# A change to a kernel

A Trainium2 kernel in Tile. Each change is traced through the code before it is run; then its result is given, and at the end why.

## The inputs

From the reference program:

~~~python
D_MODEL = 1024
BATCH = 1
SEQ = 256
DEPTH = 1
CHUNK = 64
N_MEM = 256
N_BRANCH = 4
MIX_W = D_MODEL // 2
CONV_WIDTH = 31
GLA_H = 4
GLA_DK = MIX_W // (2 * GLA_H)
GLA_DV = MIX_W // GLA_H
GLA_LOWRANK = 16
GLA_TAU = 16.0
SB_DH = 64
SB_H = MIX_W // SB_DH
SB_BLOCK = 128
LRU_BLOCKS = 8
LRU_BW = MIX_W // LRU_BLOCKS
LRU_CONV = 4
LRU_C = 8.0
MEM_H = 4
MEM_DH = D_MODEL // MEM_H
N_EXPERTS = 32
TOP_K = 4
MOE_FF = D_MODEL
SWIGLU_LIMIT = 7.0
SWIGLU_ALPHA = 1.702
MOE_BLOCK = 128
LN_EPS = 1e-5
DEEPNORM_ALPHA = (2 * DEPTH) ** 0.25
DEEPNORM_BETA = (8 * DEPTH) ** -0.25
IN_SIZES = (MIX_W, MIX_W,
            GLA_H * GLA_DK, GLA_H * GLA_DK, GLA_H * GLA_DV, GLA_H * GLA_DV, GLA_LOWRANK,
            SB_H * SB_DH, SB_H * SB_DH, SB_H * SB_DH,
            MIX_W, MIX_W,
            N_BRANCH * D_MODEL)
IN_COLS = sum(IN_SIZES)
SPLIT_POINTS = tuple(int(v) for v in np.cumsum(IN_SIZES)[:-1])
kernel_name = "hybrid_streaming_encoder_deepnorm_moe"
~~~

The reference program's inputs, by name, type and shape:

~~~text
x: float32 [1, 256, 1024]
mem: float32 [1, 256, 1024]
ln0_g: float32 [1024]
ln0_b: float32 [1024]
w_in: float32 [1, 1024, 9232]
b_in: float32 [1, 9232]
conv_a_w: float32 [1, 31, 512]
conv_a_b: float32 [1, 512]
ln_a_g: float32 [1, 512]
ln_a_b: float32 [1, 512]
gla_wa2: float32 [1, 16, 256]
gla_ba: float32 [1, 256]
gla_norm_g: float32 [1, 128]
conv_d_w: float32 [1, 4, 512]
conv_d_b: float32 [1, 512]
lru_wa: float32 [1, 8, 64, 64]
lru_ba: float32 [1, 512]
lru_wx: float32 [1, 8, 64, 64]
lru_bx: float32 [1, 512]
lru_lambda: float32 [1, 512]
w_branch: float32 [1, 4, 512, 1024]
w_out: float32 [1, 1024, 1024]
b_out: float32 [1, 1024]
ln1_g: float32 [1, 1024]
ln1_b: float32 [1, 1024]
ca_wq: float32 [1, 1024, 1024]
ca_wk: float32 [1, 1024, 1024]
ca_wv: float32 [1, 1024, 1024]
ca_wo: float32 [1, 1024, 1024]
ln2_g: float32 [1, 1024]
ln2_b: float32 [1, 1024]
router_w: float32 [1, 1024, 32]
router_b: float32 [1, 32]
moe_w1: float32 [1, 32, 1024, 2048]
moe_b1: float32 [1, 32, 2048]
moe_w2: float32 [1, 32, 1024, 1024]
moe_b2: float32 [1, 32, 1024]
ln3_g: float32 [1, 1024]
ln3_b: float32 [1, 1024]
~~~

## The kernel

This version passes the check below. Parts that the changes do not touch are left out, as marked.

~~~python
from contextlib import ExitStack
import concourse.bass as bass
import concourse.tile as tile
from concourse import mybir
from concourse._compat import with_exitstack
F32 = mybir.dt.float32
F32R = mybir.dt.float32r
BF16 = mybir.dt.bfloat16
I32 = mybir.dt.int32
AF = mybir.ActivationFunctionType
ALU = mybir.AluOpType
AX = mybir.AxisListType
ET = mybir.EngineType
PSUM = bass.MemoryType.PSUM
P = 128
D = 1024
T = 256
NT = 2
KD = 8
NE = 32
CAP = 64
NWT = 17
NEARLY = 4
POOL_PART = 5
JOIN = 4
EPS = 1e-5
ALPHA = 2.0 ** 0.25
GATE_ALPHA = 1.702
LIMIT = 7.0
NEG = -1.0e30
BIG = 1024.0
_COLS = {}
# ... lines 33 to 38 left out
NCOL = _n
@with_exitstack
def hybrid_layer_kernel(ctx: ExitStack, tc: tile.TileContext, t, dbg=None):
    nc = tc.nc
    V, A, G, PE, S = nc.vector, nc.scalar, nc.gpsimd, nc.tensor, nc.sync
    ctx.enter_context(tc.manual_schedule())
    def dump(name, ap):
        if dbg and name in dbg:
            S.dma_start(dbg[name], ap)
    xrow = t["x"].rearrange("b (n p) d -> p (b n) d", p=P)
    cp = ctx.enter_context(tc.tile_pool(name="consts", bufs=1))
    slots = {}
    def open_ring(names, **kw):
        pool = ctx.enter_context(tc.tile_pool(name="ring_" + names[0], bufs=1, reuse_waits="tile", **kw))
        slots.update((n, pool) for n in names)
    def slot(where, shape, name, dt=F32):
        return slots[where].tile(shape, dt, tag=where, name=name)
    open_ring(["m", "raw0", "raw1", "hi0", "hi1", "hi2", "lo0", "lo1", "lo2"])
    pre = ctx.enter_context(ExitStack())
    pmm = pre.enter_context(tc.tile_pool(name="pmm", bufs=2, space=PSUM, reuse_waits="tile"))
    pax = pre.enter_context(tc.tile_pool(name="pax", bufs=2, space=PSUM, reuse_waits="tile"))
    pzs = ExitStack()
    pz = pzs.enter_context(tc.tile_pool(name="pz", bufs=4, space=PSUM, side="right", reuse_waits="tile"))
    br = pre.enter_context(ExitStack())
    bp = br.enter_context(tc.tile_pool(name="branch", bufs=1))
    xs = ctx.enter_context(ExitStack())
    xp = xs.enter_context(tc.tile_pool(name="xp", bufs=1, side="right"))
    xt = [xp.tile([P, D], F32, tag="xt", bufs=2, name=f"xt{i}") for i in range(NT)]
    for i in range(NT):
        S.dma_start(xt[i], xrow[:, i, :])
    cols = cp.tile([P, NCOL], F32, name="cols")
    def col(name, j=0, rows=P):
        o = _COLS[name] + j
        return cols[:rows, o:o + 1]
    def bias_col(c):
        return col("b0", c // P) if c < 2560 else col("b1", (c - 2576) // P)
    ident = cp.tile([P, P], F32, name="ident")
# ... lines 76 to 78 left out
    eps = cp.tile([P, 1], F32, name="eps")
    G.memset(eps, EPS)
    def aggr(pool, st, tag):
        mv = pool.tile([P, 2], F32, tag=tag + "mv", name=tag + "mv", bufs=2)
        V.bn_aggr(mv, st)
        rstd = pool.tile([P, 1], F32, tag=tag + "rs", name=tag + "rs", bufs=2)
        A.activation(rstd, mv[:, 1:2], AF.Sqrt, bias=eps)
        return mv[:, 0:1], rstd
    def norm(x, mean, rstd):
        V.reciprocal(rstd, rstd)
        V.tensor_scalar(x, x, mean, rstd, ALU.subtract, ALU.mult)
    def split(src, hi, lo):
        A.copy(hi, src)
        V.tensor_tensor(lo, src, hi.bitcast(F32), ALU.subtract)
    def mm3(out, wa, xa, ks, first=True, last=True):
        (wh, wl), (xh, xl) = wa, xa
        for i in ks:
            PE.matmul(out, wh(i), xh(i), start=first and i == ks[0], stop=False)
        for i in ks:
            PE.matmul(out, wh(i), xl(i), start=False, stop=False)
        for i in ks:
            PE.matmul(out, wl(i), xh(i), start=False, stop=last and i == ks[-1])
    class Unit:
        def __init__(self, src, k, c, run):
            self.src, self.k, self.c, self.run = src, k, c, run
            self.i = len(queue)
        def load(self):
            where = "m" if self.i == 2 else f"raw{(self.i - (self.i > 2)) % 2}"
            self.raw = slot(where, [P, self.k * self.c], "w_f")
            S.dma_start(self.raw, self.src)
        def split(self):
            hi = slot(f"hi{self.i % 3}", [P, self.k * self.c], "w_hi", F32R)
            lo = slot(f"lo{self.i % 3}", [P, self.k * self.c], "w_lo", F32R)
            n = self.k * self.c * POOL_PART // 16
            if self.i == 0:
                A.copy(hi[:, :D], self.raw[:, :D])
                V.tensor_copy(hi[:, D:], self.raw[:, D:])
                n = 2 * D
            else:
                A.copy(hi, self.raw)
            if n:
                G.tensor_tensor(lo[:, :n], self.raw[:, :n], hi.bitcast(F32)[:, :n], ALU.subtract)
            if n < self.k * self.c:
                V.tensor_tensor(lo[:, n:], self.raw[:, n:], hi.bitcast(F32)[:, n:], ALU.subtract)
            self.w = tuple(a.rearrange("p (k c) -> p k c", k=self.k) for a in (hi, lo))
    queue = []
    chains, conv, heavy = [], [None], []
    def advance():
        for c in sorted(chains, key=lambda c: c is conv[0]):
            if c is conv[0] and heavy:
                heavy.pop()
                continue
            try:
                next(c)
            except StopIteration:
                chains.remove(c)
    def finish(c):
        while c in chains:
            advance()
    st_ = {"load": 0, "split": 0, "done": 0}
    def prime(nl, ns):
        while st_["load"] < min(nl, len(queue)):
            queue[st_["load"]].load()
            st_["load"] += 1
        while st_["split"] < min(ns, len(queue)):
            queue[st_["split"]].split()
            st_["split"] += 1
    def step(n=1):
        for _ in range(n):
            i = st_["done"]
            prime(i + 3, i + 2)
            advance()
            prime(i + 4, i + 3)
            r = queue[i].run(queue[i].w)
            next(r)
            advance()
            for _ in r:
                pass
            st_["done"] += 1
    def cm(ps, j, w, x, k, off=0):
        sl = slice(off + j * P, off + (j + 1) * P)
        mm3(ps[:, j, :], (lambda i: w[0][:, i, sl], lambda i: w[1][:, i, sl]),
            (lambda i: x[0][:, i, :], lambda i: x[1][:, i, :]), range(k))
    def tm(ps, n, w, x, k):
        sl = slice(n * P, (n + 1) * P)
        mm3(ps[:, n, :], (lambda i: x[0][:, i, sl], lambda i: x[1][:, i, sl]),
            (lambda i: w[0][:, i, :], lambda i: w[1][:, i, :]), range(k))
    pms, pmi = [(pz, "z")], [0]
    def psum():
        pool, tag = pms[pmi[0] % len(pms)]
        pmi[0] += 1
        return pool.tile([P, 2, T], F32, tag=tag, name="ps_mm")
    def to_cm(xn, n, dst, g, b, alloc=None):
        for q in range(2):
            ps = alloc() if alloc else pax.tile([P, 4, P], F32, tag="ax", name="ps_tr")
# ... lines 174 to 184 left out
    hT = bp.tile([P, KD, T], F32R, name="hT_lo")
    hTh = bp.tile([P, KD, T], F32R, name="hT_hi")
    hx = (hTh, hT)
    def unit_in(q, f, token_major=False):
        def run(w):
            ps = psum()
            for j in range(2):
                (tm if token_major else cm)(ps, j, w, hx, KD)
                if j == 0:
                    yield
            f(ps)
        queue.append(Unit(wi[q], KD, 256, run))
# ... lines 197 to 199 left out
    held = {}
    def eva_v(q):
        def f(ps):
            held["v", q] = ps
        return f
    def eva_g(q):
        def f(ps):
            sg = ttile(ap, 512, "a_sg").rearrange("p (b t) -> p b t", b=2)
            for j in range(2):
                c = 2 * q + j
                A.activation(sg[:, j, :], ps[:, j, :], AF.Sigmoid, bias=bias_col(512 + c * P))
                V.scalar_tensor_tensor(u[:, c, 30:286], held["v", q][:, j, :], bias_col(c * P), sg[:, j, :], ALU.add, ALU.mult)
        return f
    def ttile(pool, n, tag, bufs=None, dt=F32):
        return pool.tile([P, n], dt, tag=tag, name=tag, bufs=bufs)
    def b4(a):
        return a.rearrange("p (b t) -> p b t", b=4)
    def b2_(a):
        return a.rearrange("p (b t) -> p b t", b=2)
    hTf = xp.tile([P, KD, T], F32, name="hT_f")
    sts = [xp.tile([P, 2, 6], F32, name=f"st0{n}") for n in range(NT)]
# ... lines 221 to 226 left out
    warm = xp.tile([P, 1], F32, name="warm")
# ... lines 228 to 238 left out
    to_cm(xt[1], 1, hTf, "ln0g", "ln0b", lambda: pz.tile([P, 4, P], F32, tag="z", name="ps_tr"))
# ... lines 240 to 246 left out
    bb = bp.tile([P, 2, 512], F32, name="bb")
    ones = bp.tile([P, P], F32, name="ones")
    G.memset(ones, 1.0 / 512.0)
    nones = bp.tile([P, P], F32, name="nones")
    G.memset(nones, -1.0)
    ntri = bp.tile([P, P], F32, name="ntri")
    G.affine_select(out=ntri, in_=nones, compare_op=ALU.is_ge, fill=0.0, base=0, pattern=[[-1, P]],
                    channel_multiplier=1)
    identb = bp.tile([P, P], BF16, name="identb")
    G.tensor_copy(identb, ident)
    zmask = bp.tile([P, 3, P], BF16, name="zmask")
# ... lines 258 to 261 left out
    cmaskf = bp.tile([P, P], F32, name="cmaskf")
# ... lines 263 to 266 left out
    cmask = bp.tile([P, P], I32, name="cmask")
    G.tensor_copy(cmask, cmaskf)
    rst = bp.tile([P, 512], F32, name="rst")
    G.memset(rst, 1.0)
    G.memset(rst.rearrange("p (c s) -> p c s", s=64)[:, :, 0:1], 0.0)
    wlr = bp.tile([P, KD * 16], F32, name="wlr")
    wlr_lo = bp.tile([P, KD * 16], F32R, name="wlr_lo")
    wlr_hi = bp.tile([P, KD * 16], F32R, name="wlr_hi")
    wa2 = bp.tile([16, 256], F32, name="wa2")
    lru = bp.tile([P, 2, 4, 64], F32, name="lru")
    def small_loads():
        S.dma_start(wlr, t["w_lr"])
        S.dma_start(wa2, t["gla_wa2"])
        S.dma_start(bb[:, 0, :], t["b_in"][0:1, 1536:2048].to_broadcast([P, 512]))
        S.dma_start(bb[:, 1, :], t["b_in"][0:1, 3600:4112].to_broadcast([P, 512]))
        for m in range(2):
            for par in range(2):
                S.dma_start(lru[par * 64:(par + 1) * 64, m], t[("lru_wa", "lru_wx")[m]].rearrange("(j q) c d -> q c j d", q=2)[par])
    ap = br.enter_context(tc.tile_pool(name="br_a", bufs=1))
# ... lines 286 to 288 left out
    def ysplit(n, src):
        yh[n] = ap.tile([P, 4, T], F32R, tag="yhi", bufs=2, name=f"yh{n}")
        yl[n] = ap.tile([P, 4, T], F32R, tag="ylo", bufs=2, name=f"yl{n}")
        split(src, yh[n], yl[n])
    taps_per_step = 2
    def chain_conv():
        n = 0
        for c in range(4):
            for j in range(31):
                if j == 0:
                    V.tensor_scalar(ca[:, c, :], u[:, c, 0:T], col("caw", c), col("cab", c), ALU.mult, ALU.add)
                else:
                    V.scalar_tensor_tensor(ca[:, c, :], u[:, c, j:j + T], col("caw", 4 * j + c), ca[:, c, :],
                                           ALU.mult, ALU.add)
                n += 1
                if n % taps_per_step == 0:
                    yield
    def chain_a():
        sq = b4(ttile(ap, 4 * T, "u", dt=F32))
        ps_m = pax.tile([P, T], F32, tag="ax", name="ps_am")
# ... lines 309 to 314 left out
        ps_m = pax.tile([P, T], F32, tag="ax", name="ps_av")
# ... lines 316 to 333 left out
    tcp = xc_.enter_context(tc.tile_pool(name="br_c", bufs=1, reuse_waits="tile"))
    qc, kc = b4(ttile(tcp, 4 * T, "qc")), b4(ttile(tcp, 4 * T, "kc"))
    vc = ttile(tcp, 1024, "vc").rearrange("p (n c) -> p n c", n=NT)
    def ec_q(q):
        def f(ps):
            for j in range(2):
                V.tensor_scalar(qc[:, 2 * q + j, :], ps[:, j, :], bias_col(2576 + q * 256 + j * P), 0.125, ALU.add, ALU.mult)
        return f
    def ec_k(q):
        def f(ps):
            for j in range(2):
                A.activation(kc[:, 2 * q + j, :], ps[:, j, :], AF.Identity, bias=bias_col(3088 + q * 256 + j * P))
        return f
    def ec_v(q):
        def f(ps):
            V.tensor_tensor(vc[:, :, q * 256:(q + 1) * 256], ps,
                            bb[:, 1:2, q * 256:(q + 1) * 256].to_broadcast([P, 2, 256]), ALU.add)
        return f
    zm = zmask.rearrange("p a b -> p (a b)")
    def chain_c():
        yh[2] = ap.tile([P, 4, T], F32R, tag="yhi", bufs=2, name="yh2")
        yl[2] = ap.tile([P, 4, T], F32R, tag="ylo", bufs=2, name="yl2")
        prev = None
        for hp in range(5):
            args, sps = [], []
            if hp < 4:
                for par in range(2):
                    rows = slice(par * 64, par * 64 + 64)
                    arg = pz.tile([P, 384], F32, tag="z", name="ps_z")
# ... lines 363 to 390 left out
            if prev is not None:
                ps = pax.tile([P, T], F32, tag="ax", name="ps_yc")
# ... lines 393 to 401 left out
    tb = xs.enter_context(tc.tile_pool(name="br_b", bufs=1, side="right", reuse_waits="tile"))
    b16, e1, e2, e3 = (ttile(tb, 512, n) for n in ("b16", "e1", "e2", "e3"))
    qd, ki, ke = (b2_(ttile(tb, 512, n)) for n in ("qd", "ki", "ke"))
    vb = ttile(tb, 1024, "vb").rearrange("p (n c) -> p n c", n=NT)
    sil = b4(ttile(tb, 4 * T, "sil"))
    def chain_b0():
# ... lines 408 to 412 left out
        ps_l = pax.tile([16, T], F32, tag="ax", name="ps_lr")
        mm3(ps_l, (lambda i: lrh[:, i, :], lambda i: lrl[:, i, :]), (lambda i: hTh[:, i, :], lambda i: hT[:, i, :]), range(KD))
        lr = tb.tile([16, T], F32, tag="lr", name="lr")
# ... lines 416 to 418 left out
        ps_x = pax.tile([P, 2, T], F32, tag="ax", name="ps_ga")
        for j in range(2):
            PE.matmul(ps_x[:, j, :], wa2[:, j * P:(j + 1) * P], lr, start=True, stop=True)
        for j in range(2):
            sl = slice(j * T, (j + 1) * T)
            V.tensor_scalar(e1[:, sl], ps_x[:, j, :], col("gba", j), 0.0, ALU.add, ALU.min)
            A.activation(e2[:, sl], ps_x[:, j, :], AF.Abs, bias=col("gba", j))
        A.activation(e2, e2, AF.Exp, scale=-1.0)
        A.activation(e2, e2, AF.Ln, bias=1.0)
        yield
        yield
        V.tensor_tensor(e1, e1, e2, ALU.subtract)
        V.tensor_tensor_scan(b16, rst, e1, 0.0, ALU.mult, ALU.add)
        b3 = b16.rearrange("p (c s) -> p c s", s=64)
        V.tensor_tensor(e3.rearrange("p (c s) -> p c s", s=64), b3[:, :, 63:64].to_broadcast([P, 8, 64]), b3, ALU.subtract)
        A.activation(e1, b16, AF.Exp, scale=1.0 / 16.0)
        A.activation(e2, b16, AF.Exp, scale=-1.0 / 16.0)
        A.activation(e3, e3, AF.Exp, scale=1.0 / 16.0)
    def eb_q(ps):
        for j in range(2):
            V.scalar_tensor_tensor(qd[:, j, :], ps[:, j, :], bias_col(1024 + j * P), e1[:, j * T:(j + 1) * T], ALU.add, ALU.mult)
        chains.append(chain_b())
    def eb_k(ps):
        for j in range(2):
            V.scalar_tensor_tensor(ki[:, j, :], ps[:, j, :], bias_col(1280 + j * P), e2[:, j * T:(j + 1) * T], ALU.add, ALU.mult)
            V.scalar_tensor_tensor(ke[:, j, :], ps[:, j, :], bias_col(1280 + j * P), e3[:, j * T:(j + 1) * T], ALU.add, ALU.mult)
    def eb_v(q):
        def f(ps):
            V.tensor_tensor(vb[:, :, q * 256:(q + 1) * 256], ps,
                            bb[:, 0:1, q * 256:(q + 1) * 256].to_broadcast([P, 2, 256]), ALU.add)
        return f
    def eb_r(q):
        def f(ps):
            for j in range(2):
                c = 2 * q + j
                A.activation(sil[:, c, :], ps[:, j, :], AF.Sigmoid, bias=bias_col(2048 + c * P))
            for j in range(2):
                c = 2 * q + j
                V.scalar_tensor_tensor(sil[:, c, :], ps[:, j, :], bias_col(2048 + c * P), sil[:, c, :], ALU.add, ALU.mult)
        return f
    sil_ready = []
    def chain_b():
# ... lines 461 to 464 left out
        for par in range(2):
            ps = pax.tile([P, 4, P], F32, tag="ax", name="ps_st")
# ... lines 467 to 477 left out
        ps = pax.tile([P, 4, P], F32, tag="ax", name="ps_ke")
# ... lines 479 to 484 left out
        stt = ttile(tb, 6 * P, "state").rearrange("p (c j v) -> p c j v", c=3, j=2)
        e1c = e1.rearrange("p (j c s) -> p j c s", j=2, c=4)
        for c in range(3):
            ps = pax.tile([P, 2, P], F32, tag="ax", name="ps_kv")
# ... lines 489 to 500 left out
        for n in range(NT):
            for par in range(2):
                hr = slice(par * 64, par * 64 + 64)
                ps = pax.tile([P, 2, P], F32, tag="ax", name="ps_o")
# ... lines 505 to 544 left out
    td = xs.enter_context(tc.tile_pool(name="br_d", bufs=1, side="right", reuse_waits="tile"))
    xd = td.tile([P, 4, 260], F32, name="xd")
# ... lines 547 to 549 left out
    def ed_x(q):
        def f(ps):
            for j in range(2):
                A.activation(xd[:, 2 * q + j, 3:259], ps[:, j, :], AF.Identity, bias=bias_col(4112 + q * 256 + j * P))
        return f
    def ed_g(q):
        def f(ps):
            for j in range(2):
                A.activation(gl[:, 2 * q + j, :], ps[:, j, :], AF.Gelu_apprx_tanh, bias=bias_col(4624 + q * 256 + j * P))
            if q == 1:
                gl_ready.append(1)
        return f
    gl_ready = []
    def chain_d():
# ... lines 564 to 586 left out
        yield
        while len(chains_c_done) < 2:
            yield
            yield
        t2 = xd2.enter_context(tc.tile_pool(name="br_d2", bufs=1, reuse_waits="tile"))
# ... lines 592 to 638 left out
    def unit_gate(n, q):
        def run(w):
            ps = psum()
            cm(ps, 0, w, hx, KD)
            yield
            cm(ps, 1, w, hx, KD)
            g = ap.tile([P, 2, T], F32, tag="gate", name="gate", bufs=4)
            gates[n, q] = g
            for j in range(2):
                A.activation(g[:, j, :], ps[:, j, :], AF.Sigmoid, bias=bias_col(5136 + n * D + q * 256 + j * P))
        queue.append(Unit(wi[20 + 4 * n + q], KD, 256, run))
# ... lines 650 to 692 left out
    NMIX = len(queue)
    def until(n):
        step(n - st_["done"])
# ... lines 696 to 714 left out
    pm4 = pm4s.enter_context(tc.tile_pool(name="pm4", bufs=4, space=PSUM, side="right", reuse_waits="tile"))
# ... lines 716 to 721 left out
    xs.close()
    open_ring(["x0", "x1", "f", "h"], side="right")
    small = ExitStack()
    p3 = small.enter_context(tc.tile_pool(name="p3", bufs=1, side="right", reuse_waits="tile"))
    def bcast(name):
        o = p3.tile([P, D], F32, tag="bcast", name="bc_" + name, bufs=4)
        S.dma_start(o, t[name].rearrange("(o d) -> o d", o=1).to_broadcast([P, D]))
        return o
    mf = slot("f", [P, KD, T], "memT_f")
    mTh, mTl = (slot(x, [P, KD, T], "memT_" + x, F32R) for x in ("x0", "x1"))
    mx = (mTh, mTl)
    h = slot("h", [P, NT, D], "h")
    st1 = [p3.tile([P, 4, 6], F32, tag="st", bufs=4, name=f"st1{n}") for n in range(NT)]
    def chain_mem():
        S.dma_start(mf, t["memT"])
        S.dma_start(h, xrow)
        g0, b0, bo = bcast("ln0_g"), bcast("ln0_b"), bcast("b_out")
        for q in range(4):
            yield
            yield
            sl = slice(2 * q, 2 * q + 2)
            split(mf[:, sl, :], mTh[:, sl, :], mTl[:, sl, :])
            if q < 2:
                V.tensor_scalar(h[:, q, :], h[:, q, :], *mr0[q], ALU.subtract, ALU.mult)
                G.tensor_tensor(h[:, q, :], h[:, q, :], g0, ALU.mult)
            else:
                G.tensor_tensor(h[:, q - 2, :], h[:, q - 2, :], b0, ALU.add)
        yield
        for n in range(NT):
            yield
            V.scalar_tensor_tensor(h[:, n, :], h[:, n, :], ALPHA, bo, ALU.mult, ALU.add)
    def unit_k(q):
        def run(w):
            ps = psum()
            cm(ps, 0, w, mx, KD)
            yield
            cm(ps, 1, w, mx, KD)
            A.copy(kT[:, 2 * q:2 * q + 2, :], ps)
        queue.append(Unit(t["ca_wk"][q], KD, 256, run))
    def unit_out(q):
        def run(w):
            sl = slice(q * 256, (q + 1) * 256)
            ps = psum()
            tm(ps, 0, w, merged_x, KD)
            yield
            tm(ps, 1, w, merged_x, KD)
            for n in range(NT):
                V.tensor_tensor(h[:, n, sl], h[:, n, sl], ps[:, n, :], ALU.add)
                V.bn_stats(st1[n][:, q, :], h[:, n, sl])
        queue.append(Unit(t["w_out"][q], KD, 256, run))
    def unit_q(q):
        def run(w):
            ps = psum()
            cm(ps, 0, w, h1x, KD)
            yield
            cm(ps, 1, w, h1x, KD)
            A.activation(qT[:, 2 * q:2 * q + 2, :], ps, AF.Copy, scale=0.0625)
            chains.append(chain_att(q))
        queue.append(Unit(t["ca_wq"][q], KD, 256, run))
    def unit_v(q):
        def run(w):
            ps = psum()
            tm(ps, 0, w, mx, KD)
            yield
            tm(ps, 1, w, mx, KD)
            V.tensor_copy(vm[:, :, q * 256:(q + 1) * 256], ps)
            v_done.append(q)
        queue.append(Unit(t["ca_wv"][q], KD, 256, run))
    def half(ps, n, w, ks, first, last):
        sl = slice(n * P, (n + 1) * P)
        mm3(ps, (lambda i: oT[0][:, i, sl], lambda i: oT[1][:, i, sl]),
            (lambda i: w[0][:, i, :], lambda i: w[1][:, i, :]), ks, first, last)
    def eva_o(q, n, ps):
        sl = slice(q * 256, (q + 1) * 256)
        V.scalar_tensor_tensor(h[:, n, sl], h[:, n, sl], ALPHA, ps, ALU.mult, ALU.add)
        V.bn_stats(st2[n][:, q, :], h[:, n, sl])
    def unit_o(q):
        def run(w):
            ps = [psum()[:, 0, :] for _ in range(NT)]
            if q == 0:
                half(ps[0], 0, w, range(6), True, False)
                yield
                half(ps[1], 1, w, range(6), True, False)
                for n in range(NT):
                    half(ps[n], n, w, range(6, 8), False, True)
                    eva_o(q, n, ps[n])
            elif q == 1:
                for n in range(NT):
                    half(ps[n], n, w, range(8), True, True)
                    eva_o(q, n, ps[n])
                    if n == 0:
                        yield
            elif q == 2:
                w2 = (w, queue[st_["done"] + 1].w)
                pss = (ps, [psum()[:, 0, :] for _ in range(NT)])
                for n in range(NT):
                    for i in range(2):
                        half(pss[i][n], n, w2[i], range(8), True, True)
                        eva_o(2 + i, n, pss[i][n])
                        if n == 1 and i == 0:
                            ln2_in(0)
                    if n == 0:
                        ln2_norm(0)
                        yield
            else:
                yield
        queue.append(Unit(t["ca_wo"][q], KD, 256, run))
    unit_k(0)
    for q in range(4):
        unit_out(q)
    for q in range(1, 4):
        unit_k(q)
    for q in range(4):
        unit_q(q)
    for q in range(4):
        unit_v(q)
    for q in range(4):
        unit_o(q)
    chains.append(chain_a())
    chains.append(chain_mem())
    until(NMIX)
    assert not chains, chains
    dump("merged", merged)
    br.close()
    open_ring(["k", "v", "ah", "al", "e1", "e2", "b"])
    rt = ctx.enter_context(tc.tile_pool(name="routing", bufs=1, reuse_waits="tile"))
    merged_x = (slot("ah", [P, KD, T], "merged_hi", F32R), slot("al", [P, KD, T], "merged_lo", F32R))
    for q in range(4):
        sl = slice(2 * q, 2 * q + 2)
        split(merged[:, sl, :], merged_x[0][:, sl, :], merged_x[1][:, sl, :])
    kT = slot("k", [P, KD, T], "kT")
    vm = slot("v", [P, NT, D], "vm")
    ring = ["e1", "e2", "f", "x0", "x1", "k", "m", "raw0", "raw1", "hi1", "lo1", "hi2", "lo2", "hi0", "lo0", "ah", "al", "b"]
    ring_order = ring + (ring[:JOIN] + ["v"] + ring[JOIN:]) * (12 * NE // len(ring))
    stream = []
    for e in range(NE + 1):
        if e < NE:
            stream += [(0, e, k) for k in range(KD)]
        if e != 1:
            stream += [(1, max(e - 1, 0), k) for k in range(KD // 2)]
    w1, w2 = [[] for _ in range(NE)], [[] for _ in range(NE)]
    loaded = [0]
    def load_experts(n):
        while loaded[0] < min(n, len(stream)):
            where = ring_order[loaded[0]]
            which, e, k = stream[loaded[0]]
            loaded[0] += 1
            if which == 0:
                w = slot(where, [P, 2 * D], "w1")
                S.dma_start(w, t["moe_w1"][e, k * P:(k + 1) * P, :])
                w1[e].append(w)
            else:
                w = slot(where, [P, 2, D], "w2")
                S.dma_start(w, t["moe_w2"][e, k * 256:(k + 1) * 256, :].rearrange("(j p) c -> p j c", p=P))
                w2[e].append(w)
    misc = slot("b", [P, 2 * D], "misc")
    rw = misc[:, 0:KD * NE].rearrange("p (k e) -> p k e", k=KD)
    rb = misc[:, KD * NE:(KD + 1) * NE]
    b1f = slot("e1", [96, 2 * D], "b1f")
    tri = rt.tile([P, P], BF16, name="tri")
    onesb = rt.tile([P, P], BF16, name="onesb")
    ones32 = rt.tile([P, NE], F32, name="ones32")
    iota = rt.tile([P, T], F32, name="iota")
    aident = rt.tile([P, P], F32, name="aident")
    b12 = rt.tile([P, 2 * D], BF16, name="b12")
    b1s, b2 = b12[:96], b12[96:].bitcast(F32)
    sel = rt.tile([96, NE], BF16, name="sel")
    def chain_const():
        S.dma_start(rw, t["router_w"])
        S.dma_start(rb, t["router_b"].rearrange("(o d) -> o d", o=1).to_broadcast([P, NE]))
        G.memset(tri, 1.0)
        G.affine_select(out=tri, in_=tri, compare_op=ALU.is_gt, fill=0.0, base=0, pattern=[[1, P]], channel_multiplier=-1)
        G.memset(onesb, 1.0)
        G.memset(ones32, 1.0)
        G.iota(iota, pattern=[[1, T]], base=-int(BIG), channel_multiplier=0, allow_small_or_imprecise_dtypes=True)
        G.memset(aident, 0.0)
        G.affine_select(out=aident, in_=aident, compare_op=ALU.not_equal, fill=ALPHA, base=0, pattern=[[-1, P]],
                        channel_multiplier=1)
        G.memset(sel, 0.0)
        for j in range(3):
            G.affine_select(out=sel, in_=sel, compare_op=ALU.not_equal, fill=1.0, base=-32 * j, pattern=[[-1, NE]],
                            channel_multiplier=1)
        for j in range(3):
            S.dma_start(b1f[32 * j:32 * j + 32, :], t["moe_b1"])
        yield
        yield
        for rows in (96, 64, 32):
            for q in range(2):
                yield
                sl = slice(q * D, (q + 1) * D)
                A.copy(b1s[:rows, sl], b1f[:rows, sl])
                if rows > 32:
                    V.tensor_tensor(b1f[:rows - 32, sl], b1f[:rows - 32, sl], b1s[:rows - 32, sl], ALU.subtract)
        S.dma_start(b2, t["moe_b2"])
    chains.append(chain_const())
    step(5)
    h1x = (slot("ah", [P, KD, T], "h1T_hi", F32R), slot("al", [P, KD, T], "h1T_lo", F32R))
    hf = slot("f", [P, KD, T], "h1T_f")
    g1, b1 = bcast("ln1_g"), bcast("ln1_b")
    def chain_ln1():
        mr = [aggr(p3, st1[n], "l1") for n in range(NT)]
        for n in range(NT):
            norm(h[:, n, :], *mr[n])
        yield
        to_cm(h[:, 0, :], 0, hf, "ln1g", "ln1b")
        yield
        to_cm(h[:, 1, :], 1, hf, "ln1g", "ln1b")
        for q in range(2):
            sl = slice(4 * q, 4 * q + 4)
            split(hf[:, sl, :], h1x[0][:, sl, :], h1x[1][:, sl, :])
        for n in range(NT):
            G.tensor_tensor(h[:, n, :], h[:, n, :], g1, ALU.mult)
            G.tensor_tensor(h[:, n, :], h[:, n, :], b1, ALU.add)
            dump(f"h1_{n}", h[:, n, :])
    chains.append(chain_ln1())
    step(3)
    qT = slot("m", [P, KD, T], "qT")
    v_done = []
    oT = []
    def chain_att(hd):
        yield
        pr = p3.tile([P, NT, T], F32, tag="pr", name="pr", bufs=4)
        ps = pax.tile([P, NT, T], F32, tag="ax", name="ps_sc")
        for n in range(NT):
            for j in range(2):
                PE.matmul(ps[:, n, :], qT[:, 2 * hd + j, n * P:(n + 1) * P], kT[:, 2 * hd + j, :], start=j == 0, stop=j == 1)
        mx_ = p3.tile([P, NT], F32, tag="mx", name="mx", bufs=2)
        sm = p3.tile([P, NT], F32, tag="sm", name="sm", bufs=2)
        V.tensor_reduce(mx_, ps, AX.X, ALU.max, negate=True)
        for n in range(NT):
            A.activation(pr[:, n, :], ps[:, n, :], AF.Exp, bias=mx_[:, n:n + 1], accum_out=sm[:, n:n + 1])
        V.reciprocal(sm, sm)
        V.tensor_tensor(pr, pr, sm[:, :, None].to_broadcast([P, NT, T]), ALU.mult)
        while hd not in v_done:
            yield
        pt = p3.tile([P, 2, T], F32, tag="pt", name="pt", bufs=2)
        ps = pax.tile([P, 2, T], F32, tag="ax", name="ps_pt")
        for n in range(NT):
            for m in range(2):
                PE.transpose(ps[:, m, n * P:(n + 1) * P], pr[:, n, m * P:(m + 1) * P], ident)
        V.tensor_copy(pt, ps)
        yield
        if not oT:
            oT.extend([slot("ah", [P, KD, T], "oT_hi", F32R), slot("al", [P, KD, T], "oT_lo", F32R)])
        ps = pax.tile([P, 2, T], F32, tag="ax", name="ps_ov")
        for j in range(2):
            for m in range(2):
                PE.matmul(ps[:, j, :], vm[:, m, (2 * hd + j) * P:(2 * hd + j + 1) * P], pt[:, m, :], start=m == 0, stop=m == 1)
        sl = slice(2 * hd, 2 * hd + 2)
        split(ps, oT[0][:, sl, :], oT[1][:, sl, :])
    step(4)
    load_experts(3)
    step(4)
    load_experts(5)
    st2 = [p3.tile([P, 4, 6], F32, tag="st", bufs=4, name=f"st2{n}") for n in range(NT)]
    scr = p3.tile([P, 1], F32, name="scr")
    h2T = [None]
    def ln2_norm(n):
        norm(h[:, n, :], *aggr(p3, st2[n], "l2"))
    def ln2_in(n):
        to_cm(h[:, n, :], n, h2T[0], "ln2g", "ln2b", lambda: psum()[:, :, :].rearrange("p a (b c) -> p (a b) c", c=P))
    step(2)
    assert not chains, chains
    h2T[0] = slot("v", [P, KD, T], "h2T")
    A.activation(scr, eps, AF.Sqrt)
    load_experts(len(ring) - 1)
    step(2)
    ln2_norm(1)
    gate = rt.tile([P, NT, NE], F32, name="gate")
    key = rt.tile([P, NT, NE], F32, name="key")
    mskb = rt.tile([P, NT, NE], BF16, name="mskb")
    cnt = rt.tile([1, NE], I32, name="cnt")
    def r(nm, w=NE):
        return p3.tile([P, w], F32, tag="r_" + nm, name="r_" + nm, bufs=2)
    def logits(n):
        ps = pax.tile([P, NE], F32, tag="ax", name="ps_lg")
        for k in range(KD):
            PE.matmul(ps, h2T[0][:, k, n * P:(n + 1) * P], rw[:, k, :], start=k == 0, stop=k == KD - 1)
        return ps
    def choose(n, ps):
        lg, m8, eq, ceq, nd, ex, sm, m, ng = (r("lg"), r("m8", 8), r("eq"), r("ceq"), r("nd", 4), r("ex"),
                                              r("sum", 1), r("mask"), r("ng", 1))
        V.tensor_tensor(lg, ps, rb, ALU.add)
        dump(f"lg_{n}", lg)
        V.max(m8, lg)
        thr = m8[:, 3:4]
        V.tensor_scalar(eq, lg, thr, None, ALU.is_equal)
        V.tensor_scalar(nd, m8[:, 0:4], thr, None, ALU.is_equal)
        V.tensor_reduce(sm, nd, AX.X, ALU.add)
        yield
        V.tensor_tensor_scan(ceq, ones32, eq, 0.0, ALU.mult, ALU.add)
        V.tensor_scalar(ng, m8[:, 0:1], -1.0, None, ALU.mult)
        V.scalar_tensor_tensor(eq, ceq, sm, eq, ALU.is_le, ALU.mult)
        A.activation(ex, lg, AF.Exp, bias=ng)
        V.scalar_tensor_tensor(m, lg, thr, eq, ALU.is_gt, ALU.add)
        V.tensor_copy(mskb[:, n, :], m)
        yield m, ex
    def place(n, m):
        ps = pax.tile([P, NE], F32, tag="ax", name="ps_pos")
        if n:
            PE.matmul(ps, onesb, mskb[:, 0, :], start=True, stop=False)
        PE.matmul(ps, tri, mskb[:, n, :], start=n == 0, stop=True)
        V.scalar_tensor_tensor(key[:, n, :], m, -BIG, ps, ALU.mult, ALU.add)
    def gates_of(n, m, ex):
        s2 = r("s2", 1)
        V.scalar_tensor_tensor(ex, ex, 1.0, m, ALU.mult, ALU.mult, accum_out=s2)
        V.reciprocal(s2, s2)
        V.tensor_scalar(gate[:, n, :], ex, s2, None, ALU.mult)
    A.activation(scr, eps, AF.Exp)
    c0 = choose(0, logits(0))
    next(c0)
    ln2_in(1)
    m0, ex0 = next(c0)
    pm4s.close()
    pacc = ctx.enter_context(tc.tile_pool(name="pacc", bufs=1, space=PSUM, side="right", reuse_waits="tile"))
    acc = [[pacc.tile([P, 512], F32, name=f"acc{n}{q}") for q in range(2)] for n in range(NT)]
    def residual(n):
        for k in range(KD):
            PE.matmul(acc[n][k // 4][:, k % 4 * P:(k % 4 + 1) * P], h2T[0][:, k, n * P:(n + 1) * P], aident,
                      start=k % 4 == 0, stop=False, skip_group_check=True)
    def onehot(sg, e0, blk):
        ne = sg.shape[2]
        for n in range(NT):
            V.tensor_tensor(sg[:, n], iota[:, None, blk * CAP:(blk + 1) * CAP].to_broadcast([P, ne, CAP]),
                            key[:, n, e0:e0 + ne, None].to_broadcast([P, ne, CAP]), ALU.is_equal)
            yield
        yield
    sg0 = rt.tile([P, NT, 2, CAP], F32, tag="sg2", name="sg2")
    one0 = onehot(sg0, 0, 0)
    lg1 = logits(1)
    place(0, m0)
    residual(0)
    c1 = choose(1, lg1)
    next(c1)
    next(one0)
    m1, ex1 = next(c1)
    place(1, m1)
    ps = pax.tile([P, NE], F32, tag="ax", name="ps_cnt")
    for n in range(NT):
        PE.matmul(ps, onesb, mskb[:, n, :], start=n == 0, stop=n == NT - 1)
    next(one0)
    V.tensor_copy(cnt, ps[0:1, :])
    dump("cnt", cnt)
    gates_of(0, m0, ex0)
    gates_of(1, m1, ex1)
    A.activation(scr, eps, AF.Sigmoid)
    gT = rt.tile([P, T], F32, name="gT")[96:]
    def bias2(n):
        for q in range(2):
            PE.matmul(acc[n][q], gT[:, n * P:(n + 1) * P], b2[:, q * 512:(q + 1) * 512], start=False, stop=False,
                      skip_group_check=True)
    def gates_t():
        dump("gate", gate)
        ps = one_bank([P, T], "ps_gT")[96:]
        for n in range(NT):
            PE.matmul(ps[:, n * P:(n + 1) * P], gate[:, n, :], ident, start=True, stop=True)
        V.tensor_copy(gT, ps)
    small.close()
    pre.close()
    mp = ctx.enter_context(tc.tile_pool(name="moe", bufs=1, side="right", reuse_waits="tile"))
    xg = mp.tile([P, KD, 2, CAP], F32, name="xg")
    xo = mp.tile([P, KD, 1, CAP], F32, name="xo")
    ph = ctx.enter_context(tc.tile_pool(name="ph", bufs=1, space=PSUM, reuse_waits="tile"))
    py = ctx.enter_context(tc.tile_pool(name="py", bufs=2, space=PSUM, reuse_waits="tile"))
    def gather(e0, blk, xg, sg=None):
        ne = xg.shape[2]
        if sg is None:
            sg = mp.tile([P, NT, ne, CAP], F32, tag="sg1", name="sg1")
            list(onehot(sg, e0, blk))
        if ne > 1 and e0 == 0:
            pss = acc[1]
        else:
            ps = ph.tile([P, 2, 512], F32, tag="h", name="ps_g")
            pss = [ps[:, i, :] for i in range(2)]
        w = ne * CAP
        ps_k = [ps[:, c * w:(c + 1) * w] for ps in pss for c in range(4)]
        for k, ps in enumerate(ps_k):
            for n in range(NT):
                PE.matmul(ps, h[:, n, k * P:(k + 1) * P], sg[:, n].rearrange("p e s -> p (e s)"),
                          start=n == 0 and k % 4 == 0, stop=n == NT - 1, skip_group_check=True)
        yield
        for k, ps in enumerate(ps_k):
            o = xg[:, k].rearrange("p e s -> p (e s)")
            if k < 4:
                A.activation(o, ps, AF.Identity, bias=col("ln2b", k), scale=col("ln2g", k))
            else:
                V.tensor_scalar(o, ps, col("ln2g", k), col("ln2b", k), ALU.mult, ALU.add)
    def one_bank(shape, name):
        return py.tile(shape, F32, tag="y", name=name)
    def up(e, xg, hp_):
        for m in range(2):
            for i in range(2):
                c = (2 * m + i) * 512
                PE.matmul(hp_[m][i * 64:i * 64 + 64, :], sel[:, e:e + 1].to_broadcast([96, CAP]), b1s[:, c:c + 512],
                          start=True, stop=False, skip_group_check=True)
        for k in range(KD):
            for m in range(2):
                for i in range(2):
                    c = (2 * m + i) * 512
                    PE.matmul(hp_[m][i * 64:i * 64 + 64, :], xg[:, k, e % xg.shape[2], :], w1[e][k][:, c:c + 512],
                              start=False, stop=k == KD - 1, skip_group_check=True)
    def swiglu(hp_, g):
        sg = mp.tile([P, 512], F32, tag="sg", name="sg")
        V.tensor_scalar(g, hp_[0], LIMIT, None, ALU.min)
        A.activation(sg, g, AF.Sigmoid, scale=GATE_ALPHA)
        V.tensor_scalar(hp_[1], hp_[1], LIMIT, -LIMIT, ALU.min, ALU.max)
        V.scalar_tensor_tensor(g, hp_[1], 1.0, g, ALU.add, ALU.mult)
        V.tensor_tensor(g, g, sg, ALU.mult)
    def transpose_act(act, tag):
        ps = py.tile([P, 4, 2, CAP], F32, tag="y", name="ps_at")
        for j in range(4):
            PE.transpose(ps[:, j].rearrange("p i s -> p (i s)"), act[:, j * P:(j + 1) * P], ident)
        at = mp.tile([P, 4, 2, CAP], F32, tag=tag, name=tag)
        V.tensor_copy(at, ps)
        return at
    def scatter(e, blk, tag):
        sg = mp.tile([P, NT, 2, CAP], F32, tag="sc", name="sc")
        for n in range(NT):
            V.tensor_scalar(sg[:, n], iota[:, None, blk * CAP:(blk + 1) * CAP].to_broadcast([P, 2, CAP]),
                            key[:, n, e:e + 1], gate[:, n, e:e + 1], ALU.is_equal, ALU.mult)
        ps = py.tile([P, NT, P], F32, tag="y", name="ps_sc")
        for n in range(NT):
            PE.transpose(ps[:, n, :], sg[:, n].rearrange("p a s -> p (a s)"), ident)
        o = mp.tile([P, NT, P], F32, tag=tag, name=tag)
        A.copy(o, ps)
        return o
    def down(e, at, y=None):
        ps = py.tile([P, 512], F32, tag="y", name="ps_y")
        for k in range(KD):
            for q in range(2):
                PE.matmul(ps[q * 64:q * 64 + 64, :], at[:, k % 4, k // 4, :], w2[e][k // 2][:, k % 2, q * 512:(q + 1) * 512],
                          start=k == 0, stop=k == KD - 1, skip_group_check=True)
        if y is None:
            y = mp.tile([P, 512], F32, tag="y", name="y")
        A.copy(y, ps)
        return y
    def combine(y, sc, ns=range(NT), last=False):
        for n in ns:
            for q in range(2):
                rows = slice(q * 64, q * 64 + 64)
                PE.matmul(acc[n][q], sc[rows, n, :], y[rows, :], start=False, stop=last, skip_group_check=True)
    engines = [ET.PE, ET.Activation, ET.DVE]
    NB = T // CAP
    act0 = mp.tile([P, 512], F32, name="act0")
    acts = [[mp.tile([P, 512], F32, name=f"act{b}{i}") for b in range(1, NB)] for i in range(2)]
    def overflow_up(e, b, n_e):
        with tc.If(n_e > b * CAP, preferred_fallthrough_block=False):
            if b + 1 < NB:
                overflow_up(e, b + 1, n_e)
            list(gather(e, b, xo))
            ho = [one_bank([P, 512], "ps_ho") for _ in range(2)]
            up(e, xo, ho)
            swiglu(ho, acts[e % 2][b - 1])
    def overflow_down(e, b, n_e):
        with tc.If(n_e > b * CAP, preferred_fallthrough_block=False):
            if b + 1 < NB:
                overflow_down(e, b + 1, n_e)
            act = acts[e % 2][b - 1]
            at = transpose_act(act, "ao")
            so = scatter(e, b, "to")
            combine(down(e, at, act), so)
    g0 = gather(0, 0, xg, sg0)
    next(g0)
    n_e = [None] * NE
    at = None
    eps3 = mp.tile([P, 1], F32, name="eps3")
    for e in range(NE + 1):
        load_experts(12 * (e + 2) + 12)
        if e % 2 and e + 1 < NE:
            sg2 = rt.tile([P, NT, 2, CAP], F32, tag="sg2", name="sg2")
            list(onehot(sg2, e + 1, 0))
        if e < NE:
            n_e[e] = nc.values_load(cnt[0:1, e:e + 1], engines=engines, min_val=0, max_val=T)
            overflow_up(e, 1, n_e[e])
            if e == 0:
                list(g0)
                gates_t()
            h2 = ph.tile([P, 2, 512], F32, tag="h", name="ps_h")
            hp_ = [h2[:, m, :] for m in range(2)]
            up(e, xg, hp_)
        if e != 1:
            d = max(e - 1, 0)
            sc = scatter(d, 0, "ta")
        if e < NE:
            swiglu(hp_, act0)
        if e == 0:
            residual(1)
            at = transpose_act(act0, "at")
            y = down(0, at)
            overflow_down(0, 1, n_e[0])
            continue
        if e > 1:
            y = down(e - 1, at)
            overflow_down(e - 1, 1, n_e[e - 1])
        if e == NE:
            A.activation(eps3, eps, AF.Sqrt)
        else:
            if e == 1:
                combine(y, sc, [0])
            if e % 2 and e + 1 < NE:
                list(gather(e + 1, 0, xg, sg2))
            at = transpose_act(act0, "at")
        combine(y, sc, [1] if e == 1 else range(NT), e == NE)
        if e in range(NE - 8, NE - 8 + NT):
            bias2(e - NE + 8)
    free = iter(ring_order[len(stream):])
    g3 = slot(next(free), [P, D], "g3")
    b3_ = slot(next(free), [P, D], "b3")
    S.dma_start(g3, t["ln3_g"].rearrange("(o d) -> o d", o=1).to_broadcast([P, D]))
    S.dma_start(b3_, t["ln3_b"].rearrange("(o d) -> o d", o=1).to_broadcast([P, D]))
    orow = t["out"].rearrange("b (n p) d -> p (b n) d", p=P)
    r = slot(next(free), [P, NT, D], "r")
    st = [mp.tile([P, 2, 6], F32, name=f"l3st{n}") for n in range(NT)]
    mr = []
    def sl(q):
        return slice(q * 512, (q + 1) * 512)
    def stats(n, q):
        V.bn_stats(st[n][:, q, :], acc[n][q])
        if q:
            mr.append(aggr(mp, st[n], "l3"))
    def centre(n, q):
        V.scalar_tensor_tensor(r[:, n, sl(q)], acc[n][q], mr[n][0], g3[:, sl(q)], ALU.subtract, ALU.mult)
    def scale(n, q):
        o = r[:, n, sl(q)]
        if q == 0:
            V.scalar_tensor_tensor(o, o, mr[n][1], b3_[:, sl(q)], ALU.mult, ALU.add)
        else:
            A.mul(o, o, mr[n][1])
            G.tensor_tensor(o, o, b3_[:, sl(q)], ALU.add)
    def store(n, q):
        S.dma_start(orow[:, n, sl(q)], r[:, n, sl(q)])
    stats(0, 0)
    stats(0, 1)
    centre(0, 1)
    V.reciprocal(mr[0][1], mr[0][1])
    scale(0, 1)
    store(0, 1)
    stats(1, 0)
    stats(1, 1)
    centre(1, 1)
    V.reciprocal(mr[1][1], mr[1][1])
    scale(1, 1)
    centre(0, 0)
    scale(0, 0)
    store(0, 0)
    store(1, 1)
    centre(1, 0)
    scale(1, 0)
    store(1, 0)
def _tiles(np, w, cols):
    k, n = w.shape
    a = w.reshape(k // P, P, n // cols, cols).transpose(2, 1, 0, 3)
    return np.ascontiguousarray(a).reshape(n // cols, P, k // P * cols)
def _layout(inputs):
    import numpy as np
    i = {k: np.asarray(v) for k, v in inputs.items()}
    f = np.float32
    def colmat(v):
        return np.ascontiguousarray(v.reshape(-1, P).T)
    w_in, b_in = i["w_in"][0], i["b_in"][0]
    blr = np.zeros((P, 1), f)
    blr[:16, 0] = b_in[2560:2576]
    cols = np.concatenate(
        [colmat(b_in[:2560]), colmat(b_in[2576:]), blr, colmat(i["ln0_g"]), colmat(i["ln0_b"]), colmat(i["conv_a_w"]),
         colmat(i["conv_a_b"]), colmat(i["ln_a_g"]), colmat(i["ln_a_b"]), colmat(i["gla_ba"]), colmat(i["gla_norm_g"]),
         colmat(i["conv_d_w"]), colmat(i["conv_d_b"]), colmat(i["lru_ba"]), colmat(i["lru_bx"]),
         colmat(i["lru_lambda"]), colmat(i["ln1_g"]), colmat(i["ln1_b"]), colmat(i["ln2_g"]), colmat(i["ln2_b"])], axis=1)
    out = {
        "x": i["x"], "cols": cols, "b_in": i["b_in"],
        "w_in": np.concatenate([_tiles(np, w_in[:, :2560], 256), _tiles(np, w_in[:, 2576:], 256)]),
        "w_lr": _tiles(np, w_in[:, 2560:2576], 16)[0],
        "gla_wa2": i["gla_wa2"][0], "lru_wa": i["lru_wa"][0], "lru_wx": i["lru_wx"][0],
        "w_branch": np.concatenate([_tiles(np, i["w_branch"][0, n], 512) for n in range(4)]),
        "w_out": _tiles(np, i["w_out"][0], 256), "ca_wq": _tiles(np, i["ca_wq"][0], 256),
        "ca_wk": _tiles(np, i["ca_wk"][0], 256), "ca_wv": _tiles(np, i["ca_wv"][0], 256),
        "ca_wo": _tiles(np, i["ca_wo"][0], 256),
        "memT": i["mem"][0].T.reshape(KD, P, T).transpose(1, 0, 2),
        "router_w": i["router_w"][0].reshape(KD, P, NE).transpose(1, 0, 2), "router_b": i["router_b"][0],
        "ln0_g": i["ln0_g"], "ln0_b": i["ln0_b"], "b_out": i["b_out"][0],
        "moe_w1": i["moe_w1"][0], "moe_b1": i["moe_b1"][0], "moe_w2": i["moe_w2"][0], "moe_b2": i["moe_b2"][0],
        **{f"ln{l}_{c}": i[f"ln{l}_{c}"][0] for l in (1, 2, 3) for c in "gb"},
    }
    return {k: np.ascontiguousarray(v) for k, v in out.items()}
_OUTS = [("out", (1, T, D), "float32")]
def kernel(**inputs):
    import numpy as np
    import concourse.bacc as bacc
    from concourse.bass_utils import run_bass_kernel_spmd
    nc = bacc.Bacc("TRN2", target_bir_lowering=False, num_devices=1)
    arrays, aps = {}, {}
    for name, a in _layout(inputs).items():
        arrays[f"in_{name}"] = a
        aps[name] = nc.dram_tensor(f"in_{name}", a.shape, mybir.dt.from_np(a.dtype), kind="ExternalInput").ap()
    for name, shape, dtype in _OUTS:
        aps[name] = nc.dram_tensor(name, shape, mybir.dt.from_np(np.dtype(dtype)), kind="ExternalOutput").ap()
    with tile.TileContext(nc) as tc:
        hybrid_layer_kernel(tc, aps)
    r = run_bass_kernel_spmd(nc, [arrays], core_ids=[0])
    return r.results[0]["out"]
~~~

## The check

Each version is built for the chip and then run in the instruction-level simulator with its race detector on. The run must end, and the outputs must be finite and agree with the reference within bounds. A version can fail by a data race, a semaphore race, a deadlock, NaN or inf, wrong values, a read of memory that it has not written, or a refusal by the build. The simulator fills memory that was never written with NaN and refuses most reads of bytes that still belong to an earlier tile. Tile gives a tile its slot at its first write; tiles of one tag take their slots in the order in which the code first writes them, while other ready work may be reordered; a deadlock over slots is found when the kernel is built.

## Change 1, to the kernel above

~~~diff
--- before.py
+++ after.py
@@ -1076,11 +1076,11 @@
         for n in range(NT):
             PE.matmul(ps[:, n * P:(n + 1) * P], gate[:, n, :], ident, start=True, stop=True)
         V.tensor_copy(gT, ps)
+    print("FREE p3", tile.free_sbuf_bytes_per_partition(tc))
     small.close()
     pre.close()
     mp = ctx.enter_context(tc.tile_pool(name="moe", bufs=1, side="right", reuse_waits="tile"))
     xg = mp.tile([P, KD, 2, CAP], F32, name="xg")
-    xo = mp.tile([P, KD, 1, CAP], F32, name="xo")
     ph = ctx.enter_context(tc.tile_pool(name="ph", bufs=1, space=PSUM, reuse_waits="tile"))
     py = ctx.enter_context(tc.tile_pool(name="py", bufs=2, space=PSUM, reuse_waits="tile"))
     def gather(e0, blk, xg, sg=None):
@@ -1121,7 +1121,7 @@
                     PE.matmul(hp_[m][i * 64:i * 64 + 64, :], xg[:, k, e % xg.shape[2], :], w1[e][k][:, c:c + 512],
                               start=False, stop=k == KD - 1, skip_group_check=True)
     def swiglu(hp_, g):
-        sg = mp.tile([P, 512], F32, tag="sg", name="sg")
+        sg = mp.tile([P, 512], F32, tag="y", name="sg")
         V.tensor_scalar(g, hp_[0], LIMIT, None, ALU.min)
         A.activation(sg, g, AF.Sigmoid, scale=GATE_ALPHA)
         V.tensor_scalar(hp_[1], hp_[1], LIMIT, -LIMIT, ALU.min, ALU.max)
@@ -1168,6 +1168,7 @@
         with tc.If(n_e > b * CAP, preferred_fallthrough_block=False):
             if b + 1 < NB:
                 overflow_up(e, b + 1, n_e)
+            xo = mp.tile([P, KD, 1, CAP], F32, tag="ao", name="xo")
             list(gather(e, b, xo))
             ho = [one_bank([P, 512], "ps_ho") for _ in range(2)]
             up(e, xo, ho)
@@ -1224,6 +1225,7 @@
         combine(y, sc, [1] if e == 1 else range(NT), e == NE)
         if e in range(NE - 8, NE - 8 + NT):
             bias2(e - NE + 8)
+    print("FREE", tile.free_sbuf_bytes_per_partition(tc))
     free = iter(ring_order[len(stream):])
     g3 = slot(next(free), [P, D], "g3")
     b3_ = slot(next(free), [P, D], "b3")
~~~

### Trace

1. The diff, in order.
   - `print("FREE p3", ...)` before `small.close()`: a host call that touches no tile.
   - The fixed `xo` in `mp` is removed: 8·1·64·4 = 2048 bytes per partition.
   - `swiglu`'s `sg` moves from tag `"sg"` to tag `"y"`, which `down` also uses for `y`. Pool `mp` has `bufs=1`.
   - `xo` becomes a tile of tag `"ao"` made inside the `tc.If` of `overflow_up`. That tag also holds `at` of `transpose_act(act, "ao")`.
   - `print("FREE", ...)` after the expert loop.

2. Prints. Both call `tile.free_sbuf_bytes_per_partition(tc)`. `tile` is the module from `import concourse.tile as tile`, and no local `tile` variable appears in the printed lines of the kernel function. Whether the helper exists cannot be seen, so it carries no finding.

3. Names and space. Is the old `xo` used outside `overflow_up`? The printed uses are `gather(e, b, xo)` and `up(e, xo, ho)`, both after the new line, so each name is bound. Tag `"ao"` holds `at` of 4·2·64·4 = 2048 bytes, and `xo` is also 2048. Tag `"y"` holds two [P, 512] F32 shapes of 2048 bytes each. Two slots of 2048 bytes disappear, so space shrinks.

4. Tag `"ao"`. Could `xo` meet a live `at`?
   - For e=0, recursion goes to b=3 first. `gather` writes `xo` by A for k<4 and by V for k≥4, covering all eight k; `up` reads it on PE with `xg.shape[2]` = 1, index `e % 1` = 0. Its last reader is in that If body.
   - Then b=2 and b=1 each make their own `xo` after the inner body ends.
   - `overflow_down(0, ...)` makes `at` after those, and `down(e, at, act)` reads it in the same body.
   - For e=2 the order is `overflow_up(2)`, then `overflow_down(1)`; no lifetime crosses an If. Every holder's readers precede the next holder's first write. This closes on `up(e, xo, ho)` and `combine(down(e, at, act), so)`.

5. Tag `"y"`, first trip, e=0. In `overflow_up(0)`, `swiglu(ho, ...)` writes `sg` by `A.activation(sg, g, AF.Sigmoid, ...)`; its last reader is `V.tensor_tensor(g, g, sg, ALU.mult)` in the same call. The main `swiglu(hp_, act0)` does the same. Then `y = down(0, at)` writes `y` by `A.copy(y, ps)`. `overflow_down` passes `act` as `y`, so it makes no tile of tag `"y"`. Then comes `continue`: no `combine` of the main `y` has been issued. The single slot leaves trip 0 held.

6. Trip e=1. Who releases `y` of expert 0? Its readers are `combine(y, sc, [0])` under `if e == 1:` and `combine(y, sc, [1] if e == 1 else range(NT), ...)`. Both come late in trip 1. Before them the code issues `overflow_up(1, 1, n_e[1])`, whose bodies each call `swiglu`, and then the main `swiglu(hp_, act0)`. Each first writes a new `sg` of tag `"y"`. That write needs the slot, whose release needs both combines.

7. Can the combines run ahead of that write? The kernel enters `tc.manual_schedule()`, and the code's order puts them after. Even on PE alone, between the two combines stands `list(gather(e + 1, 0, xg, sg2))`, since 1 % 2 is true and 2 < 32. It takes `ph` tag `"h"` with `bufs=1`, held by `h2`. `h2` is released only after `swiglu(hp_, act0)` reads and rewrites `hp_[1]`. The following `transpose_act(act0, "at")` needs `act0`, finished only by `V.tensor_tensor(g, g, sg, ALU.mult)`. So the second combine sits behind PE work that needs `swiglu`, and `swiglu` needs the slot that the second combine frees. That is a cycle: `sg`(1) → release of `y`(0) → `combine` on n=1 → `gather` and transpose → `swiglu`(1) → `sg`(1). It holds whether or not any overflow branch is taken.

8. Could another slot break the cycle? `sg` has no `bufs` argument and `mp` is opened with `bufs=1`, so tag `"y"` has one slot. The earlier tag `"sg"` gave `sg` its own bytes, which is what let `y` of expert 0 span trip 1.

9. Middle and last trips. At e=2, `swiglu` finishes `sg` before `y = down(1, at)`, and `combine(y, sc, range(NT))` ends before trip 3. At e=32 there is no `swiglu`; `down(31, at)` follows the `sg` of trip 31. Only the crossing from trip 0 to trip 1 collides.

10. Weighing. The `xo` sharing and the space close. The `sg`/`y` sharing makes a slot cycle at e=1, independent of data and found over slots when the kernel is built. A silent overwrite or stale read would require the slot to be given away before its last reader, which the stated slot rules do not do. The forecast is a deadlock, reported while building.

Verdict before the run: it deadlocks (chance of passing: 4 in 100).

### Result

The version deadlocked.

~~~text
DeadlockException: Deadlock detected!
Tile sg_5630 (needed by I-5560, BassTileConditionalBlock from kernel.py::1168) is waiting for a slot of tag 'y' of pool 'moe' (bufs=1); all of that tag's slots are held by y_5405.
Tile w2_5066 (needed by I-5067, InstDMACopy from kernel.py::875) is waiting for a slot of tag 'lo2' of pool 'ring_m' (bufs=1); all of that tag's slots are held by w1_4730.
If the tiles on a line above must be live at the same time, raise bufs= for their tag or give some of them another tag.
  line 1319, in kernel: with tile.TileContext(nc) as tc:
~~~

## Trying a fix

Step 7 found this: `sg_5630`, needed by the block at line 1168, is trip 1's `sg`, and `y_5405` is expert 0's `y`. The `w2_5066` wait on `w1_4730` is likely downstream. `sg` needs a shared tag free by then; `"ao"` preserves the saving.

~~~diff
--- before.py
+++ after.py
@@ -1122,5 +1122,5 @@
                               start=False, stop=k == KD - 1, skip_group_check=True)
     def swiglu(hp_, g):
-        sg = mp.tile([P, 512], F32, tag="y", name="sg")
+        sg = mp.tile([P, 512], F32, tag="ao", name="sg")
         V.tensor_scalar(g, hp_[0], LIMIT, None, ALU.min)
         A.activation(sg, g, AF.Sigmoid, scale=GATE_ALPHA)
~~~

Tag `"y"` now holds only results of `down`, so expert 0's may span trip 1. In tag `"ao"`, `up` finishes with `xo` before `swiglu` writes `sg`, and `sg` and `at` are last read in their own call or body. All three take 2048 bytes, so space does not grow. The risk is three kinds of holder passing one slot across conditional blocks, or an independent ring fault behind the second line; both look small. Chance of passing: 91 in 100.

The patched version passed the check.

The run confirms that the `sg`/`y` pairing was the fault: both waits of the message are gone, so the `lo2` wait was downstream. It was not run on a chip. The patch cures the fault and keeps both savings of 2048 bytes. It gives up only the choice of `"y"`, and `sg` now waits for earlier `"ao"` holders. The message's `sg` is the overflow body's, which is step 6's case; step 7 argues from the main `swiglu`.

## Why change 1 failed

The rule that decides is that a tile keeps its slot until its last access, here its last reader. The message does not state it but agrees with it, since the slot is still held when the new `sg` asks for it. The holder's readers, the combines of trip 1, come behind the conditional block that asks. Before the change `sg` had a tag of its own, so a `y` that spanned trip 1 held up no `swiglu`.

On a chip. The build stops while the instructions are being ordered, so no program exists and nothing reaches a chip.

The trace in hindsight. The forecast was right. Steps 5 and 6 decided it: `y` of expert 0 is still held at `continue`, and trip 1 writes `sg` before its combines. Step 6 names the overflow bodies first, which is where the message stops; step 7 then builds its cycle on the main `swiglu(hp_, act0)`, which comes after that block in the code. Step 9's claim that only the crossing from trip 0 to trip 1 collides holds: every `y` made at e ≥ 2 is combined in its own trip. Step 4's reading of tag `"ao"` agrees with the patched version, which put a third kind of holder there and passed. The result settles the doubt of step 2, since the build went past both prints to the ordering.

To carry over. When two tiles are merged under one tag with `bufs=1`, check for each of them, across trips too, that no first write of the other, conditional bodies included, is issued between its first write and its last reader where one of its remaining readers depends on that write or is kept in order behind it; here the special cases at e = 0 and e = 1 carried `y` across a trip.
